# A change to a kernel

A Trainium2 kernel in Tile. Each change is traced through the code before it is run; then its result is given, and at the end why.

## The inputs

From the reference program:

~~~python
D_MODEL = 1024
BATCH = 1
SEQ = 256
DEPTH = 1
CONV_CH = D_MODEL // 2
CONV_WIDTH = 31
DA_HEADS = 4
DA_HEAD_DIM = 64
DA_V_DIM = 2 * DA_HEAD_DIM
ATTN_W = DA_HEADS * DA_V_DIM
N_BRANCH = 2
COL_CONV = 2 * CONV_CH
COL_Q = DA_HEADS * 2 * DA_HEAD_DIM
COL_K = DA_HEADS * 2 * DA_HEAD_DIM
COL_V = ATTN_W
COL_GATE = N_BRANCH * D_MODEL
IN_COLS = COL_CONV + COL_Q + COL_K + COL_V + COL_GATE
N_GROUPS = 4
EXPERTS_PER_GROUP = 8
N_EXPERTS = N_GROUPS * EXPERTS_PER_GROUP
TOP_K_IN_GROUP = 2
D_EXPERT = D_MODEL // 2
Q_BLOCK = 128
ROW_BLOCK = 128
EPS = 1e-6
HEAD_DIM = 64
GROUP_WIDTH = D_MODEL // 4
MIX_WIDTH = 4 * GROUP_WIDTH
N_GROUP_HEADS = GROUP_WIDTH // HEAD_DIM
SHORT_CONV_K = 3
DSWA_CONFIGS = ((128, 1), (512, 4), (2048, 16))
POOL_WINDOWS = (2, 4, 8, 16)
POOL_GROUP = GROUP_WIDTH // len(POOL_WINDOWS)
ROPE_THETA = 500000.0
ROPE_DIM = HEAD_DIM // 4
MEM_LEN = 256
XA_HEADS = 4
XA_HEAD_DIM = D_MODEL // XA_HEADS
D_FF = ((8 * D_MODEL // 3 + 127) // 128) * 128
def setup_inputs(seed=0):
    out = dict(first_inputs(seed))
    for name, value in second_inputs(seed + 1).items():
        if name != "x":
            out[name + "_2"] = value
    return out
def setup_inputs(seed=0):
    import zlib
    import numpy as np
    out = dict(_drawn_inputs(seed))
    spreads = {}
    factors = {'conv_ln_b': 2.8,
     'lambda_q1': 3.451,
     'b_router_group': 3.178,
     'b_router_expert': 3.179,
     'g_mix_2': 3.519,
     'b_forget_2': 64.0,
     'pool_scale_2': 8.0,
     'g_xa_2': 8.0,
     'g_mem_2': 8.0,
     'g_ffn_2': 18.015}
    for name, (base, spread) in spreads.items():
        noise = np.random.default_rng([zlib.crc32(name.encode()), seed]).standard_normal(out[name].shape)
        drawn = base * np.exp(spread * noise) if base else spread * noise
        out[name] = __import__('jax').numpy.asarray(drawn.astype(out[name].dtype))
    for name, factor in factors.items():
        out[name] = (out[name] * factor).astype(out[name].dtype)
    return out
~~~

## The kernel

This version passes the check below. Parts that the changes do not touch are left out, as marked.

~~~python
import math
from contextlib import ExitStack
import numpy as np
import concourse.bass as bass
import concourse.tile as tile
from concourse import mybir
from concourse.bass import ds
F32 = mybir.dt.float32
F32R = mybir.dt.float32r
I32 = mybir.dt.int32
AF = mybir.ActivationFunctionType
OP = mybir.AluOpType
AX = mybir.AxisListType
PSUM = bass.MemoryType.PSUM
P = 128
T = 256
D = 1024
KT = D // P
# ... lines 19 to 29 left out
KV_PLACE = {36: 2, 52: 2}
# ... lines 31 to 35 left out
LAST = 14
BRANCH_AT = 8
NATURAL = 1
ATT = (2, 1)
# ... lines 40 to 58 stand in the diff
        self.at = {}
        n = 0
        for name, w in spec:
            self.at[name] = (n, w)
            n += w
        self.n = n
PAR = Cols(
# ... lines 66 to 77 left out
def pack_constants():
    c = np.zeros((P, CON.n), np.float32)
    def put(name, a):
        o, w = CON.at[name]
        c[:, o : o + w] = a
    i = np.arange(P)
    put("tri", i[:, None] < i[None, :])
    diag = np.where(i[None, :] <= i[:, None], 0.0, NEG)
    put("causal", np.concatenate([np.zeros((P, P)), diag], 1))
    d = np.arange(T)[:, None] - np.arange(T)[None, :]
    m = ((d <= 128).astype(int) + (d % 4 == 0) + (d % 16 == 0)) * (d >= 0)
    dil = np.concatenate([np.where(m[P:] > 0, 0.0, NEG), m[:P, :P], m[P:]], 1)
    put("iota", np.arange(CAP)[None, :])
    put("rev4", np.arange(4, 0, -1)[None, :])
    put("rev32", np.arange(32, 0, -1)[None, :])
# ... lines 93 to 111 left out
def blocks_N(w):
    return w.reshape(KT, P, 512).transpose(1, 0, 2).reshape(P, -1)
# ... lines 114 to 117 left out
def pack(x):
# ... lines 119 to 123 left out
    def chan(v):
        return v.reshape(-1, P).T
    put("g_attn", chan(f["attn_norm_g"][0]))
    put("g_ffn1", chan(f["ffn_norm_g"][0]))
    put("taps", f["conv_dw_w"][0].reshape(31, 4, P).transpose(2, 1, 0).reshape(P, 124))
# ... lines 129 to 131 left out
    put("q_g", np.tile(f["q_norm_g"][0], 2)[:, None])
    put("k_g", np.tile(f["k_norm_g"][0], 2)[:, None])
    put("sub_g", f["subln_g"][0][:, None])
    lam = np.concatenate([f["lambda_q1"][0], f["lambda_q2"][0], f["lambda_k1"][0], f["lambda_k2"][0]])
    put("b_r", np.concatenate([f["b_router_group"][0], f["b_router_expert"][0]])[None, :])
    wr = np.concatenate([f["w_router_group"][0], f["w_router_expert"][0]], 1)
    put("w_r", wr.reshape(KT, P, 36).transpose(1, 0, 2).reshape(P, -1))
# ... lines 139 to 143 left out
    put("sconv", f["w_sconv_2"][0].reshape(3, 2, P).transpose(2, 1, 0).reshape(P, 6))
    put("ffconv", f["w_ffconv_2"][0].reshape(3, 2, NFF, P).transpose(3, 2, 1, 0).reshape(P, -1))
    o, _ = PAR.at["b_f"]
    par[:8, o] = np.tile(f["b_forget_2"][0], 2)
    w2 = f["w_in_2"][0]
    wf = w2[:, 2304:2308]
    put("w_f", np.concatenate([wf, wf], 1).reshape(KT, P, 8).transpose(1, 0, 2).reshape(P, 64))
    wp = f["w_pool_2"][0].reshape(2, P, 64)
    put("w_pool", wp.transpose(1, 0, 2).reshape(P, 128))
    wi = f["w_in"][0]
    ub = blocks_T(wi[:, :1024]).reshape(P, 2, 4, 1024).transpose(0, 2, 1, 3).reshape(P, -1)
    gb = blocks_T(wi[:, 2560:]).reshape(P, 2, 8, 1024).transpose(0, 2, 1, 3).reshape(P, -1)
    w1 = chunks(
        ub, blocks_N(wi[:, 1024:1536]), blocks_N(wi[:, 1536:2048]), blocks_N(wi[:, 2048:2560]), gb,
        blocks_T(f["w_attn_out"][0], 256), blocks_T(f["w_conv_out"][0], 256), blocks_T(f["w_out"][0]),
# ... lines 159 to 173 stand in the diff
        "par": par,
        "con": con,
        "dil": dil,
        "lam": np.ascontiguousarray(np.broadcast_to(lam, (P, 256))),
        "ident": np.eye(P, dtype=np.float32),
        "gfin": np.ascontiguousarray(np.broadcast_to(f["g_final_2"], (P, D))),
        "w1": w1,
        "w2": w2,
        "wkv": chunks(blocks_T(wk[:, :1024]), blocks_N(wk[:, 1024:1536]), blocks_N(wk[:, 1536:])),
        "wup": chunks(blocks_T(f["w_up_2"][0]).reshape(P, 2, NFF, 1024).transpose(0, 2, 1, 3).reshape(P, -1)),
        "wdn": chunks(f["w_down_2"][0].reshape(NFF, P, D).transpose(1, 0, 2).reshape(P, -1)),
        "mem": f["mem_2"][0],
        "memT": np.ascontiguousarray(f["mem_2"][0].T),
        "pos": np.ascontiguousarray(f["positions_2"][0].reshape(2, P).T),
        "we": we,
        "eye": np.ascontiguousarray(
            np.broadcast_to(np.eye(N_EXP, dtype=np.float32).reshape(N_EXP, 1, N_EXP), (N_EXP, P, N_EXP))
# ... lines 191 to 193 left out
class Rows:
    def __init__(self, at):
        self.at = at
    def __getitem__(self, index):
        return self.at(index[1])[:, index[2]]
class Net:
    def __init__(self, ctx, tc, io, out, probe=None):
        self.ctx, self.tc, self.nc, self.io, self.out = ctx, tc, tc.nc, io, out
# ... lines 202 to 204 left out
        self.blocks = []
# ... lines 206 to 209 left out
        self.horizon = 0
# ... lines 211 to 213 left out
    def t(self, pool, shape, tag, dt=F32, bufs=None):
        kw = {} if bufs is None else {"bufs": bufs}
        return pool.tile(shape, dt, tag=tag, name=self.nm(tag), **kw)
    def bank(self):
        return self.t(self.ps, [P, 512], "ps")
    def k1(self, dt=F32):
        return self.t(self.scratch, [P, T], "k1", dt, K1)
    def k2(self, dt=F32):
        return self.t(self.scratch, [P, 2 * T], "k2", dt, K2)
    def spawn(self, gen, delay=0):
        th = [gen, delay]
        self.threads.append(th)
        return th
# ... lines 227 to 233 left out
    def tick(self):
        for th in list(self.threads):
            if th[1] > 0:
                th[1] -= 1
                continue
            try:
                n = next(th[0])
                th[1] = (n or 1) - 1
            except StopIteration:
                self.threads.remove(th)
    def finish(self, *ths):
        while any(th in self.threads for th in ths):
            for th in ths:
                if th in self.threads:
                    try:
                        next(th[0])
                    except StopIteration:
                        self.threads.remove(th)
# ... lines 252 to 257 left out
    def release(self, *slots):
        for s in slots:
            self.free_slots.append(s[0])
        self.pump()
    def load_next(self):
        key, src = self.coming.pop(0)
        s = self.slot()
        if key == ("w1", 0):
            for c in (slice(0, 1024), slice(1024, 2048)):
                self.nc.sync.dma_start(s[1][:, c], src[:, c])
        else:
            self.nc.sync.dma_start(s[1][:], src)
        self.loaded[key] = s
    def pump(self, limit=None):
        if limit is not None:
            self.limit = limit
        while self.coming and len(self.loaded) < self.limit and self.free_slots:
            self.load_next()
    def take(self, key):
        while key not in self.loaded:
            assert self.coming and self.free_slots, (key, len(self.loaded))
            self.load_next()
        return self.loaded[key][1]
    def done(self, key):
        self.release(self.loaded.pop(key))
# ... lines 283 to 289 stand in the diff
        w = self.take(key)[:, half * 1024 : half * 1024 + 1024]
        r = lambda a: a.rearrange("p (k c) -> p k c", **dict(zip("kc", shape)))
        done = lambda: self.done(key) if last else None
        self.horizon -= 1
        if full:
            self.staged.append((None, (r(w),), done))
# ... lines 296 to 298 left out
        if (key, half) == (("w1", 0), 0):
            self.nc.vector.tensor_copy(hi, w)
        else:
            self.nc.scalar.activation(hi, w, AF.Copy)
# ... lines 303 to 305 left out
        self.staged.append((low, (r(hi), r(lo)), lambda: self.release(s)))
    def complete(self):
        low, parts, release = self.staged.pop(0)
        if low:
            low()
        self.splits.append((parts, release))
    def next_block(self):
        self.fill_splits()
        if not self.splits:
            if not self.staged:
                self.split_next()
            self.complete()
        return self.splits.pop(0)
    def fill_splits(self):
        for _ in range(len(self.staged)):
            self.complete()
        while len(self.splits) + len(self.staged) < AHEAD + 1 and self.horizon > 0 and self.free_slots:
            self.split_next()
    def par(self, name, j=0, w=1):
        o, _ = PAR.at[name]
# ... lines 326 to 336 left out
        for _ in range(3):
# ... lines 338 to 345 left out
        for tt in range(2):
# ... lines 347 to 356 left out
        for tt in range(2):
# ... lines 358 to 365 left out
    def hilo(self, hi, lo, src, scale=None):
        nc = self.nc
        if scale is None:
            nc.scalar.activation(hi, src, AF.Copy)
            nc.vector.tensor_tensor(lo, src, hi.bitcast(F32), OP.subtract)
        else:
            nc.scalar.activation(hi, src, AF.Copy, scale=scale)
            nc.vector.scalar_tensor_tensor(lo, src, scale, hi.bitcast(F32), OP.mult, OP.subtract)
    def mm3(self, out, l, r, start, stop, **kw):
        mm = self.nc.tensor.matmul
        mm(out, l[0], r[0], start=start, stop=False, **kw)
        mm(out, l[0], r[1], start=False, stop=False, **kw)
        mm(out, l[1], r[0], start=False, stop=stop, **kw)
    def projT(self, out, w, h, ks, col=0, start=None, stop=None):
        for k in ks:
            a = k == ks[0] if start is None else start and k == ks[0]
            z = k == ks[-1] if stop is None else stop and k == ks[-1]
            c = slice(col, col + P)
            if len(w) == 1:
                self.nc.tensor.matmul(out, w[0][:, k, c], h[2][:, k, :], start=a, stop=z)
            else:
                self.mm3(out, (w[0][:, k, c], w[1][:, k, c]), (h[0][:, k, :], h[1][:, k, :]), a, z)
    def nextT(self, out, h):
        w, release = self.next_block()
        self.projT(out, w, h, range(KT))
        release()
    def firstT(self, out, h):
        w, release = self.next_block()
        for n, (a, b) in enumerate(((0, 0), (0, 1), (1, 0))):
            for k in range(KT):
                self.nc.tensor.matmul(out, w[a][:, k, :], h[b][:, k, :], start=n + k == 0, stop=n == 2 and k == KT - 1)
        release()
    def partT(self, outs, h, first, rest):
        ws = []
        for o in outs:
            ws.append(self.next_block())
            self.projT(o, ws[-1][0], h, first, stop=False)
            yield None
        self.before_rest()
        for i, (o, (w, release)) in enumerate(zip(outs, ws)):
# ... lines 406 to 425 stand in the diff
        return [a[1][:].rearrange("p (k t) -> p k t", t=T) for a in s], s
    def norm_begin(self, gname):
        n = type("Norm", (), {})()
        n.h, n.slots = self.pair()
        n.g = gname
        n.sum = self.t(self.sm, [P, T], "sq_sum", bufs=2)
# ... lines 432 to 435 left out
    def norm_high(self, n, src, i):
        self.nc.scalar.activation(n.h[0][:, i, :], src, AF.Copy, scale=self.par(n.g, i))
        n.sq[i] = self.k1() if n.sq else n.sum
        self.nc.scalar.activation(n.sq[i][:], src, AF.Square)
    def norm_low(self, n, src, i):
        self.nc.vector.scalar_tensor_tensor(
            n.h[1][:, i, :], src, self.par(n.g, i), n.h[0][:, i, :].bitcast(F32), OP.mult, OP.subtract
        )
        if n.sq[i] is not n.sum:
            self.nc.vector.tensor_tensor(n.sum[:], n.sum[:], n.sq[i][:], OP.add)
    def norm_piece(self, n, src, i):
        self.norm_high(n, src, i)
        yield
        self.norm_low(n, src, i)
    def norm_end(self, n):
        st = self.bank()
        self.stat(st, n.sum, True, True)
# ... lines 453 to 456 left out
    def build(self):
# ... lines 458 to 467 left out
        self.xT = self.cp.tile([P, KT, T], F32, name="xT")
# ... lines 469 to 472 left out
        io = self.io
        xv = io["xT"].rearrange("(i p) t -> p i t", p=P)
        first = PAR.at["g_ffn1"][0]
        nc.scalar.dma_start(self.params[:, :first], io["par"][:, :first])
        for q in range(2):
            nc.sync.dma_start(self.xT[:, 4 * q : 4 * q + 4, :], xv[:, 4 * q : 4 * q + 4, :])
        nc.scalar.dma_start(self.ident[:], io["ident"])
        nc.gpsimd.memset(self.ones[:], 1.0)
        nc.scalar.activation(self.t(self.sm, [P, 2], "var")[:, :1], self.ones[:, :1], AF.Copy)
        full = lambda n: [((n, j), io[n][j]) for j in range(io[n].shape[0])]
        tb, nb, kb = (8, P), (2, 512), (4, 256)
        b1 = self.queue("w1", [tb] * 8 + [nb] * 12 + [tb] * 16 + [kb] * 8 + [tb] * 8)
        bm = self.queue("wkv", [tb] * 8 + [nb] * 8)
        self.blocks = []
        at = 0
        for i in range(0, 56, 4):
            n = KV_PLACE.get(i, 0)
# ... lines 490 to 497 stand in the diff
            if j >= LAG:
                self.blocks += dn[j - LAG : j - LAG + 1]
        self.blocks += dn[NFF - LAG :]
        names = ("w1", "wkv", "w2", "wup", "wdn")
        loads = {k: v for n in names for k, v in full(n)}
# ... lines 503 to 515 stand in the diff
            self.block1()
            self.experts()
            self.block2()
    def block1(self):
# ... lines 520 to 522 left out
        ts = nc.vector.tensor_scalar
        act = nc.scalar.activation
        mm = nc.tensor.matmul
# ... lines 526 to 528 left out
        halves = ((0, slice(0, P)), (1, slice(P, P + T)))
        two = lambda a: a[:].rearrange("p (a t) -> p a t", a=2)
# ... lines 531 to 533 left out
        first = PAR.at["g_ffn1"][0]
        nc.sync.dma_start(self.params[:, first:], self.io["par"][:, first:])
        nc.sync.dma_start(lam_p, self.io["lam"])
        nc.sync.dma_start(self.consts[:], self.io["con"])
        nc.sync.dma_start(self.pos[:], self.io["pos"])
# ... lines 539 to 541 left out
        for i in range(KT):
            act(h[0][:, i, :], xT[:, i, :], AF.Copy, scale=self.par("g_attn", i))
        def low(ks):
            for i in ks:
# ... lines 546 to 550 left out
        for _ in range(2):
# ... lines 552 to 606 left out
        added, last = [0], [None]
# ... lines 608 to 614 left out
        def taps(k):
            for _ in range(min(k, len(pending))):
                at = next((n for n, p in enumerate(pending) if p[0] != last[0]), 0)
# ... lines 618 to 668 left out
        self.kv = self.memory_keys()
# ... lines 670 to 718 left out
        for j in range(2):
            keys(8 + 4 * j)
            pq = [self.bank(), self.bank()]
            for b, _ in enumerate(self.projN(pq, h)):
                if b == 3:
                    qk = self.spawn(normed(j, pq))
                self.tick()
        keys(16)
        pv = [self.bank(), self.bank()]
# ... lines 728 to 730 left out
        for b, _ in enumerate(self.projN(pv, h)):
# ... lines 732 to 786 left out
        def attended(a_hl):
# ... lines 788 to 814 left out
            four = lambda a: a[:].rearrange("p (a b) -> p a b", a=4)
# ... lines 816 to 866 left out
        def watch():
            nonlocal a_slot, c_slot
            self.finish(qk) if qk in self.threads else None
            heads = []
# ... lines 871 to 899 left out
        def finish(mark):
            while mark not in marks or marks[mark] in self.threads:
                self.tick()
# ... lines 903 to 906 left out
        for q in range(4):
            w, release = self.next_block()
# ... lines 909 to 933 left out
        for q in range(4):
            w, release = self.next_block()
# ... lines 936 to 966 left out
        outs = []
# ... lines 968 to 981 left out
    def route(self, pool, raw, rn, res):
        nc = self.nc
        tt_ = nc.vector.tensor_tensor
        ts = nc.vector.tensor_scalar
        red = nc.vector.tensor_reduce
        act = nc.scalar.activation
        mm = nc.tensor.matmul
# ... lines 989 to 997 left out
        for tt in range(2):
            nc.tensor.transpose(pl[:, tt * 36 : tt * 36 + 36], raw[:36, tt * P : tt * P + P], self.ident[:36, :36])
        for tt in range(2):
# ... lines 1001 to 1033 left out
        w2 = tl([P, 2])
# ... lines 1035 to 1045 left out
        for tt in range(2):
            ts(w[:, tt, :], o1[:, tt, :], w1[:, tt : tt + 1], None, OP.mult)
        for tt in range(2):
# ... lines 1049 to 1062 left out
    def overflow(self, h2, w, rk, cnt, cmax):
        tc, nc = self.tc, self.nc
        mm = nc.tensor.matmul
# ... lines 1066 to 1075 left out
    def overflow_expert(self, h2, wo, cnt, g, e):
        tc, nc = self.tc, self.nc
        mm = nc.tensor.matmul
        pool = self.sm
        n = nc.values_load(cnt[0:1, ds(4 * g + e, 1)], min_val=0, max_val=T)
        with tc.If(n > CAP):
            one = pool.tile([P, 1, N_EXP], F32, name=self.nm("one"), tag="one", bufs=1)
            nc.sync.dma_start(one[:], self.io["eye"][ds(4 * g + e, 1)].rearrange("o p c -> p o c"))
            we = pool.tile([P, 2], F32, name=self.nm("we"), tag="over_w", bufs=1)
            sel = pool.tile([P, 2, N_EXP], F32, name=self.nm("sel"), tag="over_sel", bufs=1)
            nc.vector.tensor_tensor(sel[:], wo[:], one[:].to_broadcast([P, 2, N_EXP]), OP.mult)
            nc.vector.tensor_reduce(we[:], sel[:], AX.X, OP.add)
            ks, banks, pt = [self.k2() for _ in range(4)], [self.bank() for _ in range(4)], self.bank()
            def load(j, t):
                nc.sync.dma_start(t[:], self.io["we"][ds(g, 1), j, :, ds(512 * e, 512)].rearrange("o p c -> p (o c)"))
                return t
            for k in range(KT):
                hk = ks[k % 2]
# ... lines 1094 to 1096 left out
                for m in range(2):
                    t = load(8 * m + k, ks[2 + m])
                    for tt in range(2):
                        mm(banks[2 * m + tt][:], hk[:, tt * P : tt * P + P], t[:], start=k == 0, stop=k == 7)
            hT, a, th = ks[:2], ks[2], ks[3]
            for tt in range(2):
                nc.scalar.activation(a[:], banks[tt][:], AF.Copy)
                nc.scalar.activation(th[:], a[:], AF.Tanh, scale=0.5)
                nc.vector.scalar_tensor_tensor(th[:], th[:], 1.0, a[:], OP.add, OP.mult)
                nc.vector.tensor_scalar(a[:], banks[2 + tt][:], we[:, tt : tt + 1], None, OP.mult)
                nc.vector.tensor_tensor(a[:], a[:], th[:], OP.mult)
                for f in range(4):
                    nc.tensor.transpose(pt[:, f * P : f * P + P], a[:, f * P : f * P + P], self.ident[:])
# ... lines 1110 to 1116 stand in the diff
                                banks[i][:, tt * P : tt * P + P], wd[:, i * P : i * P + P], hT[tt][:, f * P : f * P + P],
                                start=f + tt == 0, stop=f == 3, skip_group_check=True,
                            )
                for i in range(4):
                    x = self.xT[:, 4 * half + i, :]
                    nc.vector.tensor_tensor(x, x, banks[i][:, :T], OP.add)
    def angles(self, pool):
        nc = self.nc
        ts = nc.vector.tensor_scalar
# ... lines 1126 to 1133 left out
        for name, shift in (("cos", 0.25), ("sin", 0.0)):
            n = pool.tile([P, 2, 8], F32, name=name + "_n")
            r = pool.tile([P, 2, 8], F32, name=name)
            ts(n[:], a[:], 1.0 / (2 * math.pi), shift, OP.mult, OP.add)
            ts(n[:], n[:], 12582912.0, None, OP.add)
            ts(n[:], n[:], -12582912.0, None, OP.add)
# ... lines 1140 to 1142 left out
            if shift:
                ts(r[:], r[:], math.pi / 2, None, OP.add)
            ts(r[:], r[:], 3.1415925, -3.1415925, OP.min, OP.max)
            nc.scalar.activation(r[:], r[:], AF.Sin)
            res.append(r)
# ... lines 1148 to 1151 left out
        self.mem = slot[1][:].rearrange("p (k t) -> p k t", t=T)
# ... lines 1153 to 1157 left out
        for tt in range(2):
# ... lines 1159 to 1169 left out
    def memory_keys(self):
# ... lines 1171 to 1173 left out
        for i in range(8):
# ... lines 1175 to 1177 left out
            w, release = self.next_block()
            for q in range(4):
                if q:
                    yield
                self.projT(o, w, (None, None, self.mem), (2 * q, 2 * q + 1), start=q == 0, stop=q == 3)
            release()
# ... lines 1184 to 1192 left out
        def keep(n, outs):
            for tt in range(2):
                nc.scalar.activation(
                    self.mv[:, tt, n * 512 : n * 512 + 512], outs[tt][:], AF.Copy, scale=self.mem_rn[:, tt : tt + 1]
# ... lines 1197 to 1199 left out
        for n in range(2):
            outs = [self.bank(), self.bank()]
            for b in range(4):
                w, release = self.next_block()
                for j in range(2):
                    k = 2 * b + j
# ... lines 1206 to 1229 stand in the diff
            oh[:].rearrange("p (t e r) -> p t e r", t=2, e=4),
            rk[:, :, 4 * g : 4 * g + 4].unsqueeze(3).to_broadcast([P, 2, 4, CAP]),
            self.con("iota").unsqueeze(1).unsqueeze(1).to_broadcast([P, 2, 4, CAP]), OP.is_equal,
        )
        return oh
    def experts(self):
        tc, nc = self.tc, self.nc
        mm = nc.tensor.matmul
        act = nc.scalar.activation
        stt = nc.vector.scalar_tensor_tensor
        tt_ = nc.vector.tensor_tensor
        xT = self.xT
        ident = self.ident[:]
        xflat = xT[:].rearrange("p i t -> p (i t)")
# ... lines 1244 to 1247 left out
        def routing():
            raw = self.k1()
            act(raw[:36, :], self.logits[:36, :T], AF.Copy)
# ... lines 1251 to 1269 left out
        for i in range(4 * KV_PLACE[52]):
            next(self.kv)
            self.tick()
            if i == NATURAL:
                nat = self.spawn(natural())
        self.finish(*self.threads)
        w, rk = res["w"], res["rk"]
        def one_hots(g):
            es = slice(4 * g, 4 * g + 4)
            oh = self.one_hot(rk, g) if g else res["oh"]
            ohw = self.k1()
            four = lambda a: a[:].rearrange("p (t e r) -> p t e r", t=2, e=4)
            tt_(four(ohw), four(oh), w[:, :, es].unsqueeze(3).to_broadcast([P, 2, 4, CAP]), OP.mult)
            return oh, ohw
        flat = lambda a, tt: a[:, tt * P : tt * P + P]
        def gather_half(oh, q):
            pg = self.bank()
            for j in range(4):
                k = 4 * q + j
                for tt in range(2):
                    mm(pg[:, j * P : j * P + P], h2[:, tt, k * P : k * P + P], flat(oh, tt), start=tt == 0, stop=tt == 1)
            x = self.k2()
            act(x[:], pg[:], AF.Copy)
            return x
        def gather_back(ohw):
# ... lines 1295 to 1297 left out
            back = self.k1()
            act(back[:], ps[:, :T], AF.Copy)
            return back
        def gather(g):
            oh, ohw = one_hots(g)
            xg = [gather_half(oh, q) for q in range(2)]
# ... lines 1304 to 1316 stand in the diff
                xg, back = nxt
            else:
                oh, ohw = one_hots(0)
                xg = [gather_half(oh, 0)]
# ... lines 1321 to 1327 stand in the diff
                if g == 0 and j == 4:
                    xg.append(gather_half(oh, 1))
                    back = gather_back(ohw)
                if g == 0 and j == BRANCH_AT:
                    self.overflow(h2, w, rk, res["cnt"], res["cmax"])
                    self.pump(RING[3])
                    pgu.append(self.bank())
                t = self.take(("e", g, j))
                for e in range(4):
                    mm(
# ... lines 1338 to 1341 left out
            th = self.k2()
# ... lines 1343 to 1350 left out
            hT = self.k2()
            act(hT[:], pt[:], AF.Copy)
            pd = [self.bank(), self.bank()]
            if g == 7:
# ... lines 1355 to 1365 stand in the diff
                down(g, j)
            for n in range(2):
                yb = self.k2()
                act(yb[:], pd[n][:], AF.Copy)
                for q in range(2):
                    py = self.bank()
                    for i in range(2):
                        c = (2 * q + i) * P
                        mm(py[:, i * T : i * T + T], yb[:, c : c + P], back[:], start=True, stop=True)
# ... lines 1375 to 1414 stand in the diff
    def block2(self):
        self.mixers()
        self.pump(RING[5])
# ... lines 1418 to 1420 left out
    def conv3(self, y, u, taps):
        stt = self.nc.vector.scalar_tensor_tensor
        self.nc.scalar.activation(y, u, AF.Copy, scale=taps[:, 2:3])
# ... lines 1424 to 1426 left out
    def project(self, h, gname, k=0, first=(), rest=()):
# ... lines 1428 to 1433 left out
        outs = [self.bank()[:, :T] for _ in range(k)]
        for i in self.partT(outs, h, first, rest):
            if i is not None:
                last = self.spawn(residual(i, outs[i]))
            self.tick()
        for i in range(k, 8):
            o = self.bank()[:, :T]
            self.nextT(o, h)
            last = self.spawn(residual(i, o))
            self.tick()
        self.finish(last)
        return n
    def mixers(self):
        nc = self.nc
        mm = nc.tensor.matmul
        act = nc.scalar.activation
        ts = nc.vector.tensor_scalar
        stt = nc.vector.scalar_tensor_tensor
        tt_ = nc.vector.tensor_tensor
        ident = self.ident[:]
        cp = self.cp
        halves = ((0, slice(0, P)), (1, slice(P, P + T)))
        n = self.n_mix
        h, rn, rb = n.h, n.rn, n.rb
        self.spawn(self.norm_end(n))
        s1, s2, s3 = self.slot(), self.slot(), self.slot()
        qk = s1[1][:, :1024].rearrange("p (a b c) -> p a b c", a=2, b=8)
# ... lines 1461 to 1463 left out
        def rotary(pq):
            for tt in range(2):
                act(qk[:, tt].rearrange("p a b -> p (a b)"), pq[tt][:], AF.Copy, scale=rn[:, tt : tt + 1])
            yield
            cb, sb = [a[:].unsqueeze(2).to_broadcast([P, 2, 8, 8]) for a in (self.cos, self.sin)]
            r1, r2 = qk[:, :, :, 0:8], qk[:, :, :, 8:16]
            rt = self.k2()[:].rearrange("p (i a b c) -> p i a b c", i=4, a=2, b=8)
# ... lines 1471 to 1478 left out
            for tt in range(2):
                for j in range(4):
                    nc.tensor.transpose(
                        pts[tt][:, j * P : j * P + P], qk[:, tt, 2 * j : 2 * j + 2, :].rearrange("p a b -> p (a b)"), ident
                    )
# ... lines 1484 to 1495 stand in the diff
        row = lambda i: s3[1][:8, i * T : i * T + T]
        left, right = row(0), [row(i) for i in (1, 2, 4, 3)]
        dil = s3[1][:, 5 * T : 5 * T + 640]
        nc.sync.dma_start(dil, self.io["dil"])
        def forget():
            wf = self.k1(F32R)
            self.hilo(wf[:, :64], wf[:, 64:128], self.par("w_f", 0, 64))
# ... lines 1503 to 1505 left out
            for k in range(KT):
                self.mm3(
                    pf[:8, :T], (w_f[:, 0, k, :], w_f[:, 1, k, :]), (h[0][:, k, :], h[1][:, k, :]), k == 0, k == KT - 1
# ... lines 1509 to 1512 left out
            ts(z, z, self.par("b_f")[:8], None, OP.add)
# ... lines 1514 to 1517 left out
            ts(u, e, 1.0, None, OP.add)
# ... lines 1519 to 1535 left out
        def attend(kind, hd):
            src = (qkT, fqk)[kind]
            j = 4 * kind + hd
            rows = slice(64 * (hd % 2), 64 * (hd % 2) + 64)
            q, k = src[rows, hd // 2, :], src[rows, 2 + hd // 2, :]
            s = self.bank()
            last = kind == 0
            mm(s[:, :P], q[:, :P], k[:, :P], start=True, stop=last)
            if kind:
                mm(s[:, :P], left[:, :P], right[hd][:, :P], start=False, stop=True)
            mm(s[:, P : P + T], q[:, P:], k, start=True, stop=last)
            if kind:
                mm(s[:, P : P + T], left[:, P:], right[hd], start=False, stop=True)
            yield
            p = self.k2()
            mx = self.t(self.sm, [P, 2], "mx2")
            for tt, sl in halves:
                mask = self.con("causal", P, P) if tt == 0 else (self.con("causal") if kind else dil[:, :T])
                nc.vector.tensor_tensor_reduce(p[:, sl], s[:, sl], mask, 1.0, -3e38, OP.add, OP.max, mx[:, tt : tt + 1])
            ts(mx[:], mx[:], -0.125, None, OP.mult)
            yield
            for tt, sl in halves:
                kw = {"accum_out": den[:, tt, j : j + 1]} if kind else {}
                act(p[:, sl], p[:, sl], AF.Exp, scale=0.125, bias=mx[:, tt : tt + 1], **kw)
            yield
            if not kind:
                for tt, sl in halves:
                    stt(p[:, sl], p[:, sl], 1.0, dil[:, T:][:, sl], OP.mult, OP.mult, accum_out=den[:, tt, j : j + 1])
                yield
            pt = self.bank()
            for b in range(3):
                nc.tensor.transpose(pt[:, b * P : b * P + P], p[:, b * P : b * P + P], ident)
            yield
            pT = self.k2()
            act(pT[:, :384], pt[:, :384], AF.Copy)
            yield
            if not po:
                po.extend([self.bank(), self.bank()])
            cs = slice(64 * j, 64 * j + 64)
# ... lines 1575 to 1596 stand in the diff
        def means(i, pp):
            pad = [self.k2()[:, : 16 + T] for _ in range(2)]
            nc.gpsimd.memset(pad[0][:, :16], 0.0)
            nc.gpsimd.memset(pad[1][:, :16], 0.0)
            own = self.k1()
            tt_(pad[0][:, 16:], pp, rb[:], OP.mult)
            yield
            act(own[:], pad[0][:, 16:], AF.Copy)
            cur, w = 0, 1
            for _ in range(2 * i + 1):
# ... lines 1607 to 1610 left out
            zp = self.k1()
# ... lines 1612 to 1614 left out
            ts(zp[:, 16:], zp[:, 16:], self.con("winv", i, 1), None, OP.mult)
            tt_(zp[:], zp[:], own[:], OP.subtract)
            yield
            py = self.bank()
            for g in range(2):
                rows = slice(64 * g, 64 * g + 64)
                mm(py[rows, :T], self.par("w_pool", 64 * i, 64)[rows], zp[rows, :], start=True, stop=True)
            yield
            act(m_hi[:, 6 + i, :], py[:, :T], AF.Copy, scale=self.par("p_scale", i))
            yield
            stt(m_lo[:, 6 + i, :], py[:, :T], self.par("p_scale", i), m_hi[:, 6 + i, :].bitcast(F32), OP.mult, OP.subtract)
        self.finish(fg)
        shorts = []
        for i in range(2):
            if i % 2 == 0:
                pp = self.bank()
# ... lines 1631 to 1637 stand in the diff
            tt_(
                hb[:].rearrange("p (a t) -> p a t", a=2), pa[:].rearrange("p (a t) -> p a t", a=2),
                rb[:].unsqueeze(1).to_broadcast([P, 2, T]), OP.mult,
            )
            ch = self.k1()
# ... lines 1643 to 1645 left out
            y = self.k1()
            for _ in self.conv3(y[:], ch[:], self.par("sconv", 3 * i, 3)):
                yield
            tt_(y[:], y[:], hb[:, T:], OP.mult)
            yield
            act(m_hi[:, i, :], y[:], AF.Copy)
            yield
            tt_(m_lo[:, i, :], y[:], m_hi[:, i, :].bitcast(F32), OP.subtract)
# ... lines 1654 to 1662 stand in the diff
            shorts.append(self.spawn(short(i, pa, pc)))
            self.tick()
        def attended():
            while any(th in self.threads for th in heads):
                yield
            nc.vector.reciprocal(den[:], den[:])
            on = [self.k2(), self.k2()]
# ... lines 1670 to 1680 left out
            parts = [(slice(tt * P, tt * P + P), pts[tt][:].rearrange("p (j t) -> p j t", j=4)) for tt in range(2)]
            for sl, pt in parts:
                act(m_hi[:, 2:6, sl], pt, AF.Copy)
            yield
# ... lines 1685 to 1692 stand in the diff
        def first_products():
            self.n_xa = self.project(m_hl, "g_xa", MIX_PART, (0, 1, 6, 7), (2, 3, 4, 5))
        self.before_rest = lambda: self.finish(out)
        first_products()
        self.release(s1, s2, s3)
        self.release(*m_slots)
        self.probe("x3", self.xT[:])
    def cross(self):
        nc = self.nc
        mm = nc.tensor.matmul
        act = nc.scalar.activation
        ts = nc.vector.tensor_scalar
        tt_ = nc.vector.tensor_tensor
        n = self.n_xa
        h, rn, rb = n.h, n.rn, n.rb
        o_hl, o_slots = self.pair()
        three = lambda a: a[:].rearrange("p (j t) -> p j t", j=2)
        def head(hd, pq):
            q = self.k2()
            tt_(three(q), three(pq), rb[:].unsqueeze(1).to_broadcast([P, 2, T]), OP.mult)
            yield
            s = self.bank()
            for tt in range(2):
                for j in range(2):
                    mm(
# ... lines 1718 to 1723 left out
            ts(mx[:], mx[:], -0.0625, None, OP.mult)
# ... lines 1725 to 1752 left out
            two = slice(2 * hd, 2 * hd + 2)
# ... lines 1754 to 1756 left out
        heads = []
        for hd in range(4):
            pq = self.bank()
# ... lines 1760 to 1774 left out
    def feed_forward(self):
# ... lines 1776 to 1778 left out
        tt_ = nc.vector.tensor_tensor
# ... lines 1780 to 1827 left out
        def products(js, ws, fh, tt, cs=(0, 1)):
# ... lines 1829 to 1843 left out
        def by_token():
            for q in range(4):
# ... lines 1846 to 1850 left out
                act(xn[:, tt, c * P : c * P + 512], pt[:], AF.Copy)
                yield
        def sums(tt, c, ss):
            x = xn[:, tt, c * 512 : c * 512 + 512]
            stt(x, acc[tt][c][:], 0.5, x, OP.mult, OP.add)
            act(self.k2()[:], x, AF.Square, accum_out=ss[:, c : c + 1])
# ... lines 1857 to 1870 left out
        for j in range(NFF):
            raise_(j)
            if j == LAG:
                self.spawn(by_token())
# ... lines 1875 to 1877 left out
            lower(j)
        js = list(range(NFF - LAST_PAIRS, NFF))
        ws, fh = take_pairs(js)
# ... lines 1881 to 1888 stand in the diff
            sums(0, c, ss)
        y = scale_of(ss)
        for c in range(2):
            o = self.k2()
# ... lines 1893 to 1895 left out
        for c in range(2):
            two(1, c, 0, n + 1)
            sums(1, c, ss)
        o = [self.k2(), self.k2()]
# ... lines 1900 to 1902 left out
        act(o[1][:], o[1][:], AF.Copy, scale=y)
        for c in range(2):
            give(1, c, o[c])
def trainium_kernel(tc, io, out, probe=None):
    with ExitStack() as ctx:
        Net(ctx, tc, io, out, probe).build()
def kernel(**inputs):
# ... lines 1910 to 1913 left out
    io = {
# ... lines 1915 to 1918 left out
    with tile.TileContext(nc) as tc:
        trainium_kernel(tc, io, out)
    r = _run(nc, [arrays], core_ids=[0])
    return np.ascontiguousarray(r.results[0]["out_0_dram"])[None]
~~~

## The check

Each version is built for the chip and then run in the instruction-level simulator with its race detector on. The run must end, and the outputs must be finite and agree with the reference within bounds. A version can fail by a data race, a semaphore race, a deadlock, NaN or inf, wrong values, a read of memory that it has not written, or a refusal by the build. The simulator fills memory that was never written with NaN and refuses most reads of bytes that still belong to an earlier tile. Tile gives a tile its slot at its first write; tiles of one tag take their slots in the order in which the code first writes them, while other ready work may be reordered; a deadlock over slots is found when the kernel is built.

## Change 1, to the kernel above

~~~diff
--- before.py
+++ after.py
@@ -40,19 +40,16 @@
 LNY = (1, 1, 1, 1, 1, 1, 1)
 SQ_ACT = 0
 QN_ACT = 0
-AHEAD_OF_LAST = (1, 4)
 MEM_AT = 12
 FILL = 1
-MOE_KV = 8
-MOE_AT = 6
+MOE_KV = {4: 4, 6: 8}
 RANK = 4
-V_PLACE = 3
+EARLY = 2
 MIX_PART = 3
 XA_PART = 4
 FULL = [('w1', 8), ('w1', 9), ('w1', 11), ('w1', 13), ('w1', 15), ('w1', 17), ('w1', 19)]
 NACT = 0
 ACT_EVERY = 2
-KV_EARLY = sum(KV_PLACE.values()) + MOE_KV
 LAM_INIT = 0.8 - 0.6 * math.exp(-0.3 * 0)
 class Cols:
     def __init__(self, spec):
@@ -159,15 +156,18 @@
     )
     w2 = f["w_in_2"][0]
     pa = blocks_T(w2[:, :768]).reshape(P, 3, 2, 1024).transpose(0, 2, 1, 3).reshape(P, -1)
+    qk, va = blocks_N(w2[:, 768:1280]), blocks_N(np.concatenate([w2[:, 1280:1536], w2[:, 2048:2304]], 1))
+    in_turn = [a[:, 1024 * b : 1024 * b + 1024] for b in range(EARLY) for a in (qk, va)]
     w2 = chunks(
-        blocks_N(w2[:, 768:1280]), blocks_N(np.concatenate([w2[:, 1280:1536], w2[:, 2048:2304]], 1)),
+        *in_turn, qk[:, 1024 * EARLY :], va[:, 1024 * EARLY :],
         blocks_T(w2[:, 1536:2048]), blocks_T(w2[:, 2308:]), pa,
         blocks_T(f["w_out_2"][0]), blocks_T(f["w_xq_2"][0]), blocks_T(f["w_xo_2"][0]),
     )
     wk = f["w_xkv_2"][0]
     eg, eu, ed = f["w_gate_e"][0], f["w_up_e"][0], f["w_down_e"][0]
     four = lambda a, k, n: a.reshape(8, 4, k, P, n, 512).transpose(0, 4, 2, 3, 1, 5).reshape(8, k * n, P, 2048)
-    we = np.concatenate([four(eg, KT, 1), four(eu, KT, 1), four(ed, 4, 2)], 1)
+    quarters = ed.reshape(8, 4, 2, 2, P, 4, 256).transpose(0, 5, 2, 4, 3, 1, 6).reshape(8, 8, P, 2048)
+    we = np.concatenate([four(eg, KT, 1), four(eu, KT, 1), quarters], 1)
     con, dil = pack_constants()
     arrays = {
         "xT": np.ascontiguousarray(f["x"][0].T),
@@ -283,7 +283,7 @@
     def queue(self, name, shapes):
         n = len(shapes)
         return [
-            ((name, j // 2), j % 2, s, j % 2 == 1 or j == n - 1, (name == "wkv" and j < KV_EARLY) or (name, j) in FULL) for j, s in enumerate(shapes)
+            ((name, j // 2), j % 2, s, j % 2 == 1 or j == n - 1, name == "wkv" or (name, j) in FULL) for j, s in enumerate(shapes)
         ]
     def split_next(self):
         key, half, shape, last, full = self.blocks.pop(0)
@@ -406,20 +406,22 @@
             self.projT(o, w, h, rest, start=False)
             release()
             yield i
+    def block_N(self, outs, h, b):
+        w, release = self.next_block()
+        for j in range(2):
+            k = 2 * b + j
+            for tt in range(2):
+                s = slice(tt * P, tt * P + P)
+                if len(w) == 1:
+                    self.nc.tensor.matmul(outs[tt][:], h[2][:, k, s], w[0][:, j, :], start=k == 0, stop=k == 7)
+                else:
+                    self.mm3(
+                        outs[tt][:], (h[0][:, k, s], h[1][:, k, s]), (w[0][:, j, :], w[1][:, j, :]), k == 0, k == 7
+                    )
+        release()
     def projN(self, outs, h):
         for b in range(4):
-            w, release = self.next_block()
-            for j in range(2):
-                k = 2 * b + j
-                for tt in range(2):
-                    s = slice(tt * P, tt * P + P)
-                    if len(w) == 1:
-                        self.nc.tensor.matmul(outs[tt][:], h[2][:, k, s], w[0][:, j, :], start=k == 0, stop=k == 7)
-                    else:
-                        self.mm3(
-                            outs[tt][:], (h[0][:, k, s], h[1][:, k, s]), (w[0][:, j, :], w[1][:, j, :]), k == 0, k == 7
-                        )
-            release()
+            self.block_N(outs, h, b)
             yield
     def pair(self):
         s = [self.slot(F32R), self.slot(F32R)]
@@ -490,8 +492,7 @@
             self.blocks += bm[at : at + n] + b1[i : i + 4]
             at += n
         w2 = self.queue("w2", [nb] * 8 + [tb] * 36)
-        late = KV_EARLY + V_PLACE
-        self.blocks += bm[at:late] + w2[:20] + bm[late:] + w2[20:]
+        self.blocks += bm[at:] + w2
         up, dn = self.queue("wup", [tb] * 2 * NFF), self.queue("wdn", [(1, D)] * NFF)
         for j in range(NFF):
             self.blocks += up[2 * j : 2 * j + 2]
@@ -503,13 +504,17 @@
         self.coming = [(k, loads[k]) for k in dict.fromkeys(b[0] for b in self.blocks)]
         kv_early = sum(KV_PLACE.values())
         n1 = 26 + kv_early // 2
-        of_experts = [(("e", g, j), io["we"][g, j]) for g in range(8) for j in range(24)]
-        i = 24 * MOE_AT + 16
-        n2 = n1 + (MOE_KV + 1) // 2
-        n, m = AHEAD_OF_LAST
-        of_kv, early = self.coming[n1:n2], self.coming[n2 : n2 + n]
-        m = len(of_experts) - m
-        self.coming[n1 : n2 + n] = of_experts[:i] + of_kv + of_experts[i:m] + early + of_experts[m:]
+        of_experts = [[(("e", g, j), io["we"][g, j]) for j in range(24)] for g in range(8)]
+        mixed, at = [], n1
+        for g, e in enumerate(of_experts):
+            n = MOE_KV.get(g, 0) // 2
+            mixed += e[:16] + self.coming[at : at + n]
+            at += n
+            if g == 7:
+                mixed += self.coming[at : at + EARLY]
+                at += EARLY
+            mixed += e[16:]
+        self.coming[n1:at] = mixed
         with tc.manual_schedule():
             self.horizon = 52 + sum(KV_PLACE.values())
             self.pump(2)
@@ -1110,7 +1115,10 @@
                 nc.vector.tensor_copy(hT[tt][:], pt[:])
             for half in range(2):
                 for f in range(4):
-                    wd = load(16 + 4 * half + f, ks[2 + f % 2])
+                    wd = ks[2 + f % 2]
+                    for q in range(2):
+                        src = self.io["we"][ds(g, 1), 16 + 4 * half + 2 * q + f // 2, :, ds(1024 * (f % 2) + 256 * e, 256)]
+                        nc.sync.dma_start(wd[:, q * T : q * T + T], src.rearrange("o p c -> p (o c)"))
                     for i in range(4):
                         for tt in range(2):
                             mm(
@@ -1206,24 +1214,15 @@
                     for tt in range(2):
                         ts = slice(tt * P, tt * P + P)
                         kw = dict(start=k == 0, stop=k == KT - 1)
-                        if len(w) == 1:
-                            nc.tensor.matmul(outs[tt][:], self.mem[:, k, ts], w[0][:, j, :], **kw)
-                        else:
-                            self.mm3(
-                                outs[tt][:], [a[:, k, ts] for a in self.mem_hl], [a[:, j, :] for a in w], **kw
-                            )
+                        nc.tensor.matmul(outs[tt][:], self.mem[:, k, ts], w[0][:, j, :], **kw)
                         if not (j and tt):
                             yield
                 release()
                 if b == 3:
                     self.after(0, lambda n=n, outs=outs: keep(n, outs))
+                if n and b == 3:
+                    self.release(self.mem_slot)
                 yield
-        self.release(*self.mem_slots)
-    def memory_split(self):
-        self.mem_hl, self.mem_slots = self.pair()
-        for q in range(4):
-            self.hilo(*[a[:, 2 * q : 2 * q + 2, :] for a in self.mem_hl], self.mem[:, 2 * q : 2 * q + 2, :])
-        self.release(self.mem_slot)
     def one_hot(self, rk, g):
         oh = self.k1()
         self.nc.vector.tensor_tensor(
@@ -1304,13 +1303,16 @@
             return xg, gather_back(ohw)
         self.limit = 0
         def down(g, j):
-            n, f = j // 4, j % 4
+            q = j // 2
             t = self.take(("e", g, 16 + j))
-            for e in range(4):
-                mm(
-                    pd[n][32 * e : 32 * e + 32, :], hT[:, f * P + 32 * e : f * P + 32 * e + 32],
-                    t[:, 512 * e : 512 * e + 512], start=f == 0, stop=f == 3,
-                )
+            for i in range(2):
+                f = 2 * (j % 2) + i
+                for e in range(4):
+                    mm(
+                        pd[q // 2][32 * e : 32 * e + 32, q % 2 * T : q % 2 * T + T],
+                        hT[:, f * P + 32 * e : f * P + 32 * e + 32], t[:, 1024 * i + T * e : 1024 * i + T * e + T],
+                        start=q % 2 + f == 0, stop=f == 3, skip_group_check=True,
+                    )
             self.done(("e", g, 16 + j))
         for g in range(8):
             if g:
@@ -1321,7 +1323,7 @@
             pgu = [self.bank()]
             if g:
                 pgu.append(self.bank())
-            if g == MOE_AT:
+            if g == 6:
                 self.pump(LAST)
             for j in range(16):
                 m, k = j // 8, j % 8
@@ -1355,11 +1357,9 @@
                 self.release(h2_slot)
                 self.pump(RING[4])
                 break
-            if g == MOE_AT:
-                for _ in range(4 * MOE_KV):
-                    next(self.kv)
-                    self.tick()
-                self.memory_split()
+            for _ in range(4 * MOE_KV.get(g, 0)):
+                next(self.kv)
+                self.tick()
             if g == 1:
                 self.cos, self.sin = self.angles(self.cp)
             for j in range(8):
@@ -1375,40 +1375,41 @@
                     s = slice((2 * n + q) * 512, (2 * n + q) * 512 + 512)
                     tt_(xflat[:, s], xflat[:, s], py[:], OP.add)
         n2 = self.n_mix = self.norm_begin("g_mix")
-        def back_half(n):
-            yb = self.k2()
-            act(yb[:], pd[n][:], AF.Copy)
-            yield
-            pys = []
-            for q in range(2):
-                py = self.bank()
-                for i in range(2):
-                    c = 2 * q + i
-                    mm(py[:, i * T : i * T + T], yb[:, c * P : c * P + P], back[:], start=True, stop=True)
-                pys.append(py)
-            yield
-            for q in range(2):
-                s = slice((2 * n + q) * 512, (2 * n + q) * 512 + 512)
-                tt_(xflat[:, s], xflat[:, s], pys[q][:], OP.add)
-            ks = range(4 * n, 4 * n + 4)
-            for k in ks:
+        def back_quarter(q):
+            yb = self.k1()
+            act(yb[:], pd[q // 2][:, q % 2 * T : q % 2 * T + T], AF.Copy)
+            yield
+            py = self.bank()
+            for i in range(2):
+                mm(py[:, i * T : i * T + T], yb[:, i * P : i * P + P], back[:], start=True, stop=True)
+            yield
+            s = slice(q * 512, q * 512 + 512)
+            tt_(xflat[:, s], xflat[:, s], py[:], OP.add)
+            for k in (2 * q, 2 * q + 1):
                 self.norm_high(n2, xT[:, k, :], k)
-            for k in ks:
+            for k in (2 * q, 2 * q + 1):
                 self.norm_low(n2, xT[:, k, :], k)
+        self.horizon = 2 * EARLY
+        self.fill_splits()
+        self.fill_splits()
+        self.pq, self.pv = [[self.bank(), self.bank()] for _ in range(2)]
+        def early(outs, b):
+            self.block_N(outs, n2.h, b)
+            self.tick()
         for j in range(8):
             down(7, j)
+            if j == 7:
+                self.horizon = len(self.blocks)
+            self.tick()
+            if j % 2:
+                last = self.spawn(back_quarter(j // 2))
+                self.tick()
             if j == 3:
-                self.horizon = 2 * AHEAD_OF_LAST[0]
-                self.spawn(back_half(0))
-            self.tick()
-            if j >= 3:
-                self.fill_splits()
-        last = self.spawn(back_half(1))
-        for i in range(4 * V_PLACE):
-            next(self.kv)
-            self.tick()
-            if i == 3:
-                self.horizon = len(self.blocks)
+                early(self.pq, 0)
+            elif j == 4:
+                early(self.pv, 0)
+        early(self.pq, 1)
+        early(self.pv, 1)
         self.finish(last)
         self.horizon = len(self.blocks)
         self.probe("x2", xT[:])
@@ -1484,12 +1485,12 @@
             yield
             for tt in range(2):
                 act(qkT[:, :, tt * P : tt * P + P], pts[tt][:].rearrange("p (j t) -> p j t", j=4), AF.Copy)
-        pq = [self.bank(), self.bank()]
-        for b, _ in enumerate(self.projN(pq, h)):
+        pq, pv = self.pq, self.pv
+        for b in range(EARLY, 4):
+            self.block_N(pq, h, b)
             if b == 3:
                 rope = self.spawn(rotary(pq))
             self.tick()
-        pv = [self.bank(), self.bank()]
         def keep_v():
             for tt in range(2):
                 act(v[:, tt, :], pv[tt][:], AF.Copy, scale=rn[:, tt : tt + 1])
@@ -1575,22 +1576,23 @@
             mm(po[0][:, cs], pT[:, 0:P], v[:, 0, cs], start=True, stop=True)
             mm(po[1][:, cs], pT[:, P : 2 * P], v[:, 0, cs], start=True, stop=False)
             mm(po[1][:, cs], pT[:, 2 * P : 3 * P], v[:, 1, cs], start=False, stop=True)
-        for b, _ in enumerate(self.projN(pv, h)):
-            if b == 0:
+        for b in range(EARLY, 4):
+            self.block_N(pv, h, b)
+            if b == EARLY:
                 fg = self.spawn(forget())
             if b == 3:
                 self.after(0, keep_v)
-                self.finish(rope)
-                heads = [self.spawn(attend(0, 0))]
             self.tick()
+        heads = []
         for j in range(4):
             if j % 2 == 0:
                 pq = self.bank()
             o = pq[:, j % 2 * T : j % 2 * T + T]
             self.nextT(o, h)
             self.after(0, lambda j=j, o=o: tt_(fqk[:, j, :], o, rb[:], OP.mult))
-            if j < 3:
-                heads.append(self.spawn(attend(0, j + 1)))
+            if j:
+                self.finish(rope)
+                heads.append(self.spawn(attend(0, j - 1)))
             self.tick()
         m_hl, m_slots = self.pair()
         m_hi, m_lo = m_hl
@@ -1631,7 +1633,7 @@
             o = pp[:, i * T : i * T + T]
             self.nextT(o, h)
             shorts.append(self.spawn(means(i, o)))
-            heads.append(self.spawn(attend(1, i)))
+            heads.append(self.spawn(attend(*((0, 3), (1, 0))[i])))
             self.tick()
         def short(i, pa, pc):
             hb = self.k2()
@@ -1654,9 +1656,11 @@
         for i in range(2):
             pa = self.bank()
             self.nextT(pa[:, :T], h)
-            heads.append(self.spawn(attend(1, 2 + i)))
+            heads.append(self.spawn(attend(1, 1 + i)))
             self.tick()
             self.nextT(pa[:, T:], h)
+            if i:
+                heads.append(self.spawn(attend(1, 3)))
             self.tick()
             pc = self.bank()
             self.nextT(pc[:, :T], h)
@@ -1685,8 +1689,6 @@
             for sl, pt in parts:
                 tt_(m_lo[:, 2:6, sl], pt, m_hi[:, 2:6, sl].bitcast(F32), OP.subtract)
         out = self.spawn(attended())
-        for _ in self.kv:
-            self.tick()
         while any(th in self.threads for th in shorts):
             self.tick()
         self.release(*n.slots)
@@ -1881,8 +1883,9 @@
         two = lambda tt, c, a, b: products(js[a:b], ws[a:b], fh[a:b], tt, (c,))
         act(self.t(self.sm, [P, 2], "var")[:, :1], self.ones[:, :1], AF.Sqrt)
         n = LAST_PAIRS - 1
-        for c in range(2):
-            two(0, c, 0, n)
+        for j in range(n):
+            for c in range(2):
+                two(0, c, j, j + 1)
         ss = self.t(self.sm, [P, 2], "xmx")
         for c in range(2):
             two(0, c, n, n + 1)
~~~

### Trace

1. Hunks, in order.
 - Constants: `MOE_KV` becomes a dict, `EARLY = 2`; three names go.
 - `pack`: w2's first eight blocks are interleaved; down weights are packed as `quarters`.
 - `queue`: every wkv block is full.
 - `block_N` is split out of `projN`.
 - `build`: `blocks` and `coming` are reordered.
 - `overflow_expert`: two DMAs per `wd`.
 - `memory_keys`: one path; `mem_slot` is released at the end.
 - `down`: 256-column quarters in the `pd` banks.
 - Experts loop: key/value work at g=4 and g=6.
 - Tail: `back_quarter`, early products into `self.pq`, `self.pv`.
 - `mixers`: blocks 2 and 3 only, heads shifted later, kv drain removed.
 - `feed_forward`: loop order.

2. Do the down weights match their use? `ed` is reshaped to (g, e, fh, fi, p, q, c) and transposed to (g, q, fh, p, fi, e, c). So chunk j is 2q+fh and a column is 1024·fi+256·e+c. `down` takes `q = j // 2`, `f = 2 * (j % 2) + i` and `t[:, 1024 * i + T * e : ...]`. At j=0: q 0, f 0 and 1. At j=5: q 2, f 2 and 3. At j=7: q 3, f 2 and 3. They agree. Overflow's index 16+4·half+2·q+f//2 with column 1024·(f%2)+256·e names the same bytes, and `wd[:, q * T : ...]` fills all 512 columns before the `i * P` slices are read.

3. Do two quarters in one bank spoil each other? `start=q % 2 + f == 0` is true only for an even q at f=0, once per expert quadrant. The Trainium skill says a first-flag matmul clears the bits of the whole bank over the quadrants it writes, and that a later one without it overwrites where the bit is clear. At j=2, columns 256..511 have clear bits, so f=0 overwrites and f=1..3 add. Each e starts at partition 32·e with 32 rows, its own quadrant. j=4 moves to `pd[1]` with a start. Sums are right.

4. Can ACT read `pd[0][:, :T]` while PE writes the other half? After j=1, `back_quarter(0)` copies the first half, and `down(7, 2)` then writes the same bank. The Trainium skill warns that such a pair collides even at disjoint columns. Both go through one Tile tensor, whose same-bank accesses from two engines are serialised. The j=2 matmul waits for the copy.

5. Is `n2.h` written before `block_N` reads it? The ticks by hand:
 - j=1 spawns quarter 0, and the tick copies.
 - j=2 ticks the matmul into `py`.
 - j=3's first tick adds and writes h for k=0,1. Quarter 1 is spawned and copies. `early(self.pq, 0)` reads k=0,1: written.
 - j=4: quarter 1's matmul; `early(self.pv, 0)` reads k=0,1, and its tick writes k=2,3.
 - j=5, 6, 7 carry quarter 2 through; j=7 spawns quarter 3.
 - `early(self.pq, 1)` reads k=2,3: written.
 - `self.finish(last)` closes quarter 3, so k=4..7 are there before mixers.
 `n.sum` is first written at k=0, since `n.sq` is then empty.

6. Does the block order match? `in_turn` gives qk0, va0, qk1, va1, then qk2, qk3, va2, va3. Consumption is pq0, pv0, pq1, pv1, then pq 2,3 and pv 2,3. Equal.

7. Load order: wkv has 16 blocks; 4 go in block1, leaving 12 blocks, 6 keys, from `n1` = 28. g=4 inserts 2 keys and g=6 inserts 4, each after the 16 gate/up chunks, where the kv loop stands. At g=7 two w2 keys precede e[16:], and the two `fill_splits` calls precede `down(7, 0)`. The slice `[n1:at]` replaces exactly 8 keys.

8. kv generator: the value blocks yield 3+1 times and the key blocks are counted as 4 by the loops. 16+32 further nexts serve 12 blocks; the last one passes `self.release(self.mem_slot)` before its yield, and the tick runs `keep`. The removed drain has nothing left to drive. With every wkv block full, `w[0]` alone is right and `mem_hl` has no printed reader.

9. Does the removed drain strand a waiting thread? `finish(out)` advances only `out`, while `attended` yields until all heads are gone; an unfinished head would loop for ever. The last head, `attend(1, 3)`, needs six nexts. It gets one at the tick after its spawn and one at the tick after `short(1)` is spawned. The loop over `shorts` ticks until short 1 ends; its printed tail alone has two yields, so at least two further ticks. `partT` with `MIX_PART` 3 adds three ticks before `before_rest`. That makes seven at least, against six. Heads spawned earlier, of seven nexts at most, are done too.

10. Inputs of the heads: `finish(rope)` precedes `attend(0, 0)` at j=1, so `qkT` is written. `keep_v` runs in the tick of pv block 3. `fqk` rows 0..3 are multiplied before `attend(1, 0)` is spawned, and `finish(fg)` precedes that too. `po` still opens once.

11. Is `rn` written when `rotary` uses it? Before, four ticks passed up to and including rotary's first; now there are two, at b=2 and b=3, with `norm_end` ahead of `rotary` in the thread list. `norm_end` must write `rn` by its second next. Its lines after `self.stat` are left out, so this cannot be closed by text.

12. PSUM banks at the tail: `pd` 2, pq and pv 4, `py` one at a time: 7. In mixers pq, pv, the norm's bank, `pf` and two transposes come to 8 at most. Among the heads, around `short(0)`: `po` 2, pc, two `pt`, one `py`, then the second pa: 7, since `hb` reads the first pa at short's start. The bank has eight, so no cycle shows if the means yield once per trip; those lines are left out.

13. Scratch: `yb` in k1 is [128, 256], holding its quarter exactly, and live k1 tiles at the tail fall (two squares rather than four). In mixers the later heads overlap the means' pads in k2 somewhat more. `K2` is not printed; with p tiles living three or four ticks the peak is about 6. Slots: the pair for `mem_hl` is gone and `mem_slot` returns earlier, which offsets splits held earlier.

14. `feed_forward`: each (c, j) product is issued once, j ascending for each c, so the accumulation order of each bank is unchanged.

15. Weighing: indices, flags and orders all agree. What remains rests on unprinted lines: `rn`'s timing (G or D if late) and k2 depth (D). The riskiest new access is the read of half a `pd` bank while the other half is still to be accumulated; `start=q % 2 + f == 0` together with Tile's same-bank order closes it. The forecast is a pass.

Verdict before the run: it passes the check (chance of passing: 77 in 100).

### Result

The version passed the check.

## Why change 1 passed

A near version read memory that it had not written, or went out of bounds:

~~~text
RuntimeError: Attempt to read data for sbuf tensor slot20_653_4459 (id: 510) accessed memory that's potentially conflicting with
  - slot20_620_4296 (line 216, 
~~~

From that version to this one:

~~~diff
--- before.py
+++ after.py
@@ -1401,4 +1401,5 @@
             if j == 7:
                 self.horizon = len(self.blocks)
+            self.tick()
             if j % 2:
                 last = self.spawn(back_quarter(j // 2))
@@ -1408,6 +1409,4 @@
             elif j == 4:
                 early(self.pv, 0)
-            elif j == 6:
-                self.tick()
         early(self.pq, 1)
         early(self.pv, 1)
~~~

The easiest place to break was the first early product. `early(self.pq, 0)` multiplies rows k=0 and k=1 of `n2.h`, which only the third resumption of `back_quarter(0)` writes, through `norm_high` and `norm_low`. `tick` resumes each ready thread once. Quarter 0 gets its first resumption in the tick after its spawn at j=1 (copy of `pd`) and its second in j=2's added `self.tick()` (products into `py`). Its third is j=3's added tick, ahead of `early(self.pq, 0)`. Likewise quarter 1 writes k=2 and 3 in j=4's tick, before `early(self.pq, 1)`.

In the near version j=2 had no tick. At j=3 the tick after the spawn gave quarter 0 only its second resumption, so `early(self.pq, 0)` issued its reads before the writes existed. The message fits: `slot20_653_4459` was read while its bytes conflicted with `slot20_620_4296`, an earlier tile. That the read tile is half of `n2.h` is likely; the message names no reading instruction.

The deciding rule comes from the code and the message: a tile's rows must be written earlier in the emitted program than their first read. Tile's dependency tracking cannot order a read after a write emitted later.

On a chip. No chip run of this version is shown, and a pass in the simulator leaves that open.

The trace in hindsight. The forecast was right. Step 5 decided it by counting resumptions up to "j=3's first tick adds and writes h for k=0,1"; step 15 nevertheless ranked the `pd` half-bank read as riskiest.

Step 1, "three names go": four go, `AHEAD_OF_LAST`, `MOE_AT`, `V_PLACE` and `KV_EARLY`. Step 5, "j=4: quarter 1's matmul": it is issued in the tick inside `early(self.pq, 0)` at j=3. Step 5, "its tick writes k=2,3": j=4's own tick does, before `early(self.pv, 0)`. Step 5, "`self.finish(last)` closes quarter 3": the tick in `early(self.pv, 1)` already ended it. Step 7, "4 go in block1": `range(4 * KV_PLACE[52])` drives two of them in `experts`.

Steps 11, 12 and 13 rested on left-out lines; the pass settles `rn`'s timing, the banks and the k2 depth for the simulator.

To carry over. When products are moved into a loop that advances generator threads by ticks, count each producer's resumptions up to the first read of its rows, including ticks hidden in helpers such as `early`.
